# A change to a kernel

A Trainium2 kernel in raw Bass. Each change is traced through the code before it is run; then its result is given, and at the end why.

## The inputs

From the reference program:

~~~python
D_MODEL = 1024
BATCH = 1
SEQ = 512
DEPTH = 1
D_MIX = 2 * D_MODEL
SSD_INNER = D_MIX // 2
SSD_HEAD_DIM = 64
SSD_HEADS = SSD_INNER // SSD_HEAD_DIM
SSD_GROUPS = 2
SSD_HEADS_PER_GROUP = SSD_HEADS // SSD_GROUPS
SSD_STATE = 128
CONV_WIDTH = 4
CONV_DIM = SSD_INNER + 2 * SSD_GROUPS * SSD_STATE
CHUNK = 128
POOL_WINDOWS = (2, 4, 8, 16)
POOL_WIDTH = D_MIX - SSD_INNER
POOL_GROUP_DIM = POOL_WIDTH // len(POOL_WINDOWS)
IN_PROJ_DIM = SSD_INNER + CONV_DIM + SSD_HEADS + POOL_WIDTH
MEM_LEN = 256
XATTN_HEADS = 4
XATTN_HEAD_DIM = D_MODEL // XATTN_HEADS
D_FF = int(math.ceil((8 * D_MODEL / 3) / 256) * 256)
EPS = 1e-6
DEPTH_2 = 2
N_A_LAYERS = DEPTH_2 // 2
N_B_LAYERS = DEPTH_2 - N_A_LAYERS
HEAD_DIM = 64
SB_HEADS = D_MODEL // HEAD_DIM
NSA_HEADS = D_MODEL // HEAD_DIM
NSA_KV_GROUPS = 4
NSA_HPG = NSA_HEADS // NSA_KV_GROUPS
CMP_LEN = 32
CMP_STRIDE = 16
CMP_HIDDEN = 256
SEL_LEN = 64
SEL_TOPK = 16
WINDOW = 512
D_FF_2 = 4 * D_MODEL
ROPE_THETA = 500000.0
def setup_inputs(seed=0):
    out = dict(first_inputs(seed))
    for name, value in second_inputs(seed + 1).items():
        if name != "x":
            out[name + "_2"] = value
    return out
def setup_inputs(seed=0):
    import zlib
    import numpy as np
    out = dict(_drawn_inputs(seed))
    spreads = {}
    factors = {'conv_b': 2.851,
     'd_skip': 6.62,
     'ssd_norm': 4.462,
     'pool_scale': 4.826,
     'xattn_norm': 8.0,
     'mem_norm': 8.0,
     'ffn_norm': 4.197,
     'kv_norm_2': 8.0,
     'cmp_pos_2': 2.78,
     'nsa_gate_b_2': 7.194,
     'final_norm_2': 2.87}
    for name, (base, spread) in spreads.items():
        noise = np.random.default_rng([zlib.crc32(name.encode()), seed]).standard_normal(out[name].shape)
        drawn = base * np.exp(spread * noise) if base else spread * noise
        out[name] = __import__('jax').numpy.asarray(drawn.astype(out[name].dtype))
    for name, factor in factors.items():
        out[name] = (out[name] * factor).astype(out[name].dtype)
    return out
~~~

## The kernel

This version passes the check below. Parts that the changes do not touch are left out, as marked.

~~~python
import concourse.bass as bass
from concourse import mybir
import numpy as np
F = mybir.dt.float32
I32 = mybir.dt.int32
R = mybir.dt.float32r
BF = mybir.dt.bfloat16
ALU = mybir.AluOpType
ACT = mybir.ActivationFunctionType
AX = mybir.AxisListType
S, D, ML = 512, 1024, 256
NEG = -1.0e30
# ... lines 13 to 29 left out
def constants():
    c = np.zeros((128, NCONST), np.float32)
    def put(name, a):
        at, w = CONST[name]
# ... lines 34 to 46 left out
        at = CONST["CNT"][0] + 16 * n
# ... lines 48 to 51 left out
        at = CONST["NEGM"][0] + 32 * b
# ... lines 53 to 56 left out
    rs = np.zeros((128, S), np.float32)
# ... lines 58 to 69 left out
class Mark:
    def __init__(self, lane, sem, by=1):
        self.lane, self.sem, self.by, self.n, self.values, self.final = lane, sem, by, 0, {}, False
    def up(self, *key):
        self.n += self.by
        self.lane.last = (self.sem, self.n)
        if key:
            assert not self.final or self.values[key] == self.n, (self.sem.name, key)
            assert self.final or key not in self.values, (self.sem.name, key)
            self.values[key] = self.n
        return self.sem, self.by
    def name(self, *key):
        self.values[key] = self.n
    def at(self, *key):
        if not self.final:
            return self.sem, self.by
        return self.sem, self.values[key]
    def now(self):
        return self.sem, self.n
class Skipped:
    def then_inc(self, sem, by):
        return None
# ... lines 92 to 96 left out
    def wait_ge(self, sem, value):
        if self.seen.get(sem.name, 0) < value:
            self.seen[sem.name] = value
            if self.e is not None:
                self.e.wait_ge(sem, value)
# ... lines 102 to 115 left out
        self.reciprocal = e.reciprocal if e else self.skip
# ... lines 117 to 139 left out
    def next(self):
        b = self.bufs[self.i % len(self.bufs)]
        self.i += 1
        return b
# ... lines 144 to 146 left out
def program(nc, A, cols_d, const_d, out_d):
    NR, NH = 5, 4
# ... lines 149 to 155 left out
    def sb(name, shape, dt=F):
        t = nc.alloc_sbuf_tensor_at(name, shape, dt, offset=base[0])
        base[0] += size(shape, dt)
        assert base[0] <= limit, (name, base[0], limit)
        return t
# ... lines 161 to 163 left out
        def sb(self, name, shape, dt=F):
            t = nc.alloc_sbuf_tensor_at(f"{self.tag}_{name}", shape, dt, offset=self.at)
            self.at += size(shape, dt)
            assert self.at <= limit, (name, self.at, limit)
            return t
# ... lines 169 to 174 left out
    H = sb("H", [128, 8, S])
    RAW = [sb(f"raw{i}", [128, 1024]) for i in range(NR)]
# ... lines 177 to 179 left out
    X = Pair(sb("XH", [128, 8, S], R), sb("XL", [128, 8, S], R))
    RS0 = base[0]
    rs = sb("rs", [128, S])
    acc = Buf(sb("acc", [128, S]))
    sqr = Ring([Buf(sb(f"sq{i}", [128, S])) for i in range(2)])
    tmp = Ring([Buf(sb(f"tmp{i}", [128, S])) for i in range(4)])
# ... lines 186 to 189 left out
    PS = [Buf(nc.alloc_psum_tensor(f"ps{i}", [128, 512], F)) for i in range(8)]
# ... lines 191 to 197 left out
    w_in = [mark(s_, f"weights_in_{i}", 16) for i in range(NR)]
# ... lines 199 to 205 left out
    h_new, v_made = mark(v_, "h_new"), mark(v_, "dve_made")
    a_made, g_made = mark(a_, "act_made"), mark(g_, "pool_made")
    act_squared = mark(a_, "act_squared")
    proj, turned = mark(pe_, "projected"), mark(pe_, "turned")
    summed, scored, mixed = mark(pe_, "summed"), mark(pe_, "scored"), mark(pe_, "mixed")
    def col(name, k, n=1, p=128):
        at, _ = COLS[name]
        return cols[0:p, at + k:at + k + n]
    def con(name, p0=0, p1=128, a=0, b=None):
        at, w = CONST[name]
        return cst[p0:p1, at + a:at + (w if b is None else b)]
    use = {}
    def plan(buf, ev, *freed):
        assert ev not in use, ev
        use[ev] = (buf.t, buf.freed)
        buf.freed = list(freed)
    def take(e, ev):
        t, freed = use[ev]
        for m, key in freed:
            e.wait_ge(*m.at(*key))
        return t
    def got(ev):
        return use[ev][0]
# ... lines 229 to 232 left out
    RW, RI, U, UI, plain_units = [], {}, [], {}, set()
    raw_done = {}
    def raw(name, ap):
        RI[name] = len(RW)
# ... lines 237 to 239 left out
        UI[name] = len(U)
        U.append((kind, r, shape))
        return UI[name]
    def unit(name, ap, plain=False):
        r = raw(name, ap)
        q = operand(name, "unit", r, ap.shape[1:])
        if plain:
            plain_units.add(q)
        raw_done[r] = [(proj, ("unit", q))] if plain else [(w_lo, (q,))]
# ... lines 249 to 251 left out
        before = pairs_of.get("last")
# ... lines 253 to 256 left out
        raw_done[b] = [(w_lo, (q0,)), (g_made, ("wsum", name, 1))]
        raw_done[a] = [(w_lo, (q1,)), (g_made, ("wsum", name, 1))]
        pairs_of[name] = (a, b, q0, before)
        pairs_of["last"] = name
    def wcols(w, c0, n=128, r0=0, r1=None):
        v = w[r0:(r1 if r1 is not None else w.shape[0]), :].rearrange("(k p) n -> p k n", p=128)
        return v[:, :, c0:c0 + n]
# ... lines 264 to 344 left out
    for o in range(4):
        unit(f"nc{o}", wcols(nkv, 128 * o))
    for r in range(8):
        kind, o = r // 2 % 2, r % 2
        if r < 4:
            unit(f"nk{kind}{o}", wcols(nkv, 512 + 512 * kind + 128 * o))
        else:
            unit(f"nv{kind}{o}", wcols(nkv, 768 + 512 * kind, 256, 512 * o, 512 * o + 512))
# ... lines 353 to 360 stand in the diff
    mlp_units("n", 1)
    SU0 = PH0 + 65536
    SU = [Phase(SU0 + 4096 * i, "su").sb(f"s{i}", [128, 8, 128]) for i in range(2)]
    def shaped(t, i):
        k, n = U[i][2]
        return t[:, 0:k * n].rearrange("p (k n) -> p k n", k=k)
    def raw_tile(r):
        ap = RW[r]
        k, n = ap.shape[1:]
        return RAW[r % NR][:, 0:k * n].rearrange("p (k n) -> p k n", k=k)
    def wait_source(e, i):
# ... lines 372 to 374 left out
        else:
            e.wait_ge(*w_in[r % NR].at(r))
# ... lines 377 to 380 left out
        return raw_tile(r)[:, 1::2, :] if kind == "odd" else raw_tile(r)
    def sp_weight(e, r):
# ... lines 383 to 385 left out
        e.dma_start(raw_tile(r), RW[r]).then_inc(*w_in[r % NR].up(r))
    nexts = {}
    def act_weights(e, upto):
        for i in range(nexts["hi"], min(upto + 1, len(U))):
            nexts["hi"] = i + 1
            if i in plain_units:
                continue
            wait_source(e, i)
            if i >= NH:
                e.wait_ge(*proj.at("unit", i - NH))
            e.copy(shaped(WH[i % NH], i), source(i)).then_inc(*w_hi.up(i))
    def dve_weights(e, upto):
        for i in range(nexts["lo"], min(upto + 1, len(U))):
            nexts["lo"] = i + 1
            if i in plain_units:
                continue
            wait_source(e, i)
            e.wait_ge(*w_hi.at(i))
            e.tensor_tensor(shaped(WL[i % NH], i), source(i), shaped(WH[i % NH], i).bitcast(F),
                            ALU.subtract).then_inc(*w_lo.up(i))
    def pool_sums(e, name, turned):
        a, b, q0, before = pairs_of[name]
        ta, tb = raw_tile(a), raw_tile(b)
        e.wait_ge(*w_in[b % NR].at(b))
        if turned:
            e.wait_ge(*x_lo.at("t" + turned, 0))
        elif before:
            e.wait_ge(*w_lo.at(UI[before + ":12"]))
        e.tensor_tensor(SU[0][:, 0:4, :], tb[:, 0::2, :], tb[:, 1::2, :], ALU.add).then_inc(*g_made.up())
        e.wait_ge(*g_made.now())
        e.wait_ge(*w_in[a % NR].at(a))
        e.tensor_tensor(SU[0][:, 4:8, :], SU[0][:, 0:4, :], ta[:, 0::2, :], ALU.subtract).then_inc(
            *g_made.up("wsum", name, 0))
        if turned:
            e.wait_ge(*x_lo.at("t" + turned, 1))
# ... lines 421 to 426 left out
    def mm(e, out, a, b, start, stop):
        return e.matmul(out, a, b, start=start, stop=stop, skip_group_check=True)
    def project(e, name, x, tag, out, key, nk=8, c=0, k0=0, n=S, m=128):
        i = UI[name]
        e.wait_ge(*w_lo.at(i))
        wh, wl = shaped(WH[i % NH], i), shaped(WL[i % NH], i)
        for k in range(nk):
            e.wait_ge(*x_lo.at(tag, k0 + k))
            xh, xl = x.hi[:, k0 + k, 0:n], x.lo[:, k0 + k, 0:n]
            mm(e, out, wh[:, k, c:c + m], xh, k == 0, False)
            mm(e, out, wh[:, k, c:c + m], xl, False, False)
            f = mm(e, out, wl[:, k, c:c + m], xh, False, k == nk - 1)
        f.then_inc(*proj.up(*key))
        if not proj.final:
            proj.name("unit", i)
    def act_hi(e, x, tag, k, src, scale=None, n=S):
        if scale is None:
            e.copy(x.hi[:, k, 0:n], src).then_inc(*x_hi.up(tag, k))
        else:
            e.activation(x.hi[:, k, 0:n], src, ACT.Copy, scale=scale).then_inc(*x_hi.up(tag, k))
    def dve_lo(e, x, tag, k, src, scale=None, n=S):
        hi, lo = x.hi[:, k, 0:n], x.lo[:, k, 0:n]
        e.wait_ge(*x_hi.at(tag, k))
        if scale is None:
            e.tensor_tensor(lo, src, hi.bitcast(F), ALU.subtract).then_inc(*x_lo.up(tag, k))
        else:
            e.scalar_tensor_tensor(lo, src, scale, hi.bitcast(F), ALU.mult, ALU.subtract).then_inc(*x_lo.up(tag, k))
    def turns(e, out, blocks):
        for o, p, src, ident in blocks:
            f = e.transpose(out[0:p, o:o + src.shape[0]], src, ident)
        return f
# ... lines 458 to 485 left out
    def act_square(e, n, k, src):
        e.activation(square_of(e, n, k)[:, :], src, ACT.Square).then_inc(*act_squared.up(n, k))
    def pool_add(e, n, k, squared):
        if k and not lone(n, k):
# ... lines 490 to 494 left out
            e.tensor_tensor(a[:, :], a[:, :], got(("sq", n, k))[:, :], ALU.add).then_inc(*g_made.up("acc", n, k))
# ... lines 496 to 512 left out
    def act_root(e, n):
        e.wait_ge(*summed.at(n))
        e.activation(std(n), got(("sum", n))[:, 0:4], ACT.Sqrt, bias=EPS[norm_eps[n]],
                     scale=1.0 / 1024).then_inc(*a_made.up("root", n))
    def dve_inv(e, n):
        e.wait_ge(*a_made.at("root", n))
        e.reciprocal(inv(n), std(n)).then_inc(*v_made.up("inv", n))
    def dve_diag(e, n):
        d = take(e, ("diag", n))
        e.wait_ge(*v_made.at("inv", n))
        e.tensor_tensor(d[:, :].rearrange("p (i c) -> p i c", i=4), con("I").unsqueeze(1).to_broadcast([128, 4, 128]),
                        inv(n).unsqueeze(2).to_broadcast([128, 4, 128]), ALU.mult).then_inc(*v_made.up("diag", n))
# ... lines 525 to 530 left out
    def act_rs(e, n, readers):
# ... lines 532 to 534 left out
        e.copy(rs[:, :], got(("spread", n))[:, :]).then_inc(*a_made.up("rs", n))
    def scaled(e, n, dst, bank, p=128):
        e.wait_ge(*a_made.at("rs", n))
        return e.tensor_tensor(dst, bank[0:p, :], rs[0:p, :], ALU.mult)
    def add_h(e, ver, was, o, src):
        e.wait_ge(*h_new.at(was, o))
        e.tensor_tensor(H[:, o, :], H[:, o, :], src, ALU.add).then_inc(*h_new.up(ver, o))
# ... lines 542 to 548 left out
        at = CONST[name][0] - CONST["TRI"][0]
# ... lines 550 to 555 left out
    def act_start(e):
# ... lines 557 to 559 left out
        for k in range(8):
            if k % 2 == 0:
                e.wait_ge(*turned.at("x", k + 1))
# ... lines 563 to 578 left out
    def pe_start(e):
        e.wait_ge(*eye_in.at(0))
        for k in range(8):
# ... lines 582 to 584 left out
            f.then_inc(*turned.up("x", k))
    def dve_start(e):
# ... lines 587 to 590 left out
        for k in range(8):
            for c in {0: (0, 2), 2: (4,), 4: (6,)}.get(k, ()):
                e.wait_ge(*turned.at("x", c))
# ... lines 594 to 603 left out
        e.tensor_copy(Ib[:, :], con("I"))
# ... lines 605 to 608 left out
        e.tensor_tensor(g12, col("first", 0, 8), col("ng", 0, 8), ALU.mult).then_inc(*v_made.up("const"))
        e.wait_ge(*v_made.at("const"))
    ph = Phase(PH0, "mx")
# ... lines 612 to 627 left out
    sums = Ring([Buf(early.sb(f"s{i}", [128, 528])) for i in range(4)])
# ... lines 629 to 732 left out
        tmp.i = 0
# ... lines 734 to 746 left out
    def pe_mix_late(e, n):
        kind, *a = JM[n]
        if kind == "dt":
            t = take(e, ("dtT",))
            e.wait_ge(*v_made.at("scaled", n))
            src = got(("dts",))
            f = turns(e, t, [(16 * i, 128, src[0:16, 128 * i:128 * i + 128], con("I", 0, 16, 0, 16)) for i in range(4)])
            f.then_inc(*turned.up("dt"))
        elif kind == "xbc":
# ... lines 756 to 764 left out
            else:
                src = bc[:, k - 8, :] if k >= 8 else xsf[:, k, :]
# ... lines 767 to 845 left out
        e.activation(tcol(5), tcol(5), ACT.Exp, scale=-1.0).then_inc(*a_made.up("eabs"))
# ... lines 847 to 951 left out
        bank = got(("mix", n))
# ... lines 953 to 956 left out
        elif kind in ("v", "xbc"):
# ... lines 958 to 1027 left out
    def dve_mix_late(e, n):
        kind, *a = JM[n]
        if kind == "v":
            k = a[0]
            w = 2 << (k // 2)
            src, t = got(("vsum", k)), got(("pad", n))
# ... lines 1034 to 1042 left out
        elif kind == "xbc":
            k = a[0]
            t = got(("turn", n))
            if k < 8:
# ... lines 1047 to 1049 left out
                src = t[:, :].rearrange("p (c j d) -> p c j d", c=4, j=2)
# ... lines 1051 to 1108 left out
        e.tensor_tensor(sel[:, 0, :], con("I", 0, 48, 0, 16), con("I", 0, 48, 16, 32), ALU.add).then_inc(*v_made.up())
        e.wait_ge(*v_made.now())
        e.tensor_tensor(sel[:, 0, :], sel[:, 0, :], con("I", 0, 48, 32, 48), ALU.add).then_inc(*v_made.up())
# ... lines 1112 to 1165 left out
    def pool_mix(e):
        e.wait_ge(*v_made.at("pads"))
        for k in range(8):
            src, step = got(("pad", k + 1)), 1
# ... lines 1170 to 1172 left out
            for n in range(k // 2 + 1):
# ... lines 1174 to 1181 left out
                src, step = d, 2 * step
# ... lines 1183 to 1206 left out
    mst = Phase(PH0 + 92672, "mm").sb("mst", [128, 8])
    mt = Phase(PH0 + 4 * 8 * S * 4 + 8192, "mm").sb("mt", [128, 2, D])
# ... lines 1209 to 1241 left out
    def act_mix_out(e):
        fence(e, "heads")
        for o in range(8):
# ... lines 1245 to 1257 left out
            if o == 2:
# ... lines 1259 to 1266 left out
                e.activation(mst[:, 4:6], mst[:, 4:6], ACT.Sqrt, bias=EPS[1e-6],
                             scale=1.0 / 1024).then_inc(*a_made.up("memroot"))
# ... lines 1269 to 1312 left out
    ph = Phase(PH0 + 2 * 4 * 8 * S + 2 * 4 * 8 * ML, "xa")
# ... lines 1314 to 1346 left out
    def act_tokens(e, tag, dst, width, nt, scale=None):
        for t in range(nt):
            e.wait_ge(*proj.at("tok", tag, t))
            src = got(("tok", tag, t))[:, 0:width]
# ... lines 1351 to 1645 left out
    tiles = Ring([Buf(pht.sb(f"up{i}", [128, S])) for i in range(4)])
# ... lines 1647 to 1664 left out
        e.tensor_tensor(t[3], b2[0], t[1], ALU.subtract).then_inc(*g_made.up("turned", tag, j))
# ... lines 1666 to 1710 left out
                    plan(tiles.next(), (self.tag, "up", c + m), (x_lo, (f"{self.tag}{g}", c + m - self.c0(g))))
# ... lines 1712 to 1714 left out
        def plan(self, late):
            for n, (kind, g, c) in enumerate(self.jobs):
                if self.paired(n):
                    plan(psr.next(), (self.tag, "A", n), (v_made, (self.tag, "sum_b", n)))
                    plan(psr.next(), (self.tag, "C", n), (v_made, (self.tag, "sum_a", n)))
                else:
                    freed = (h_new, (f"{self.tag}{g}", c)) if kind == "down" else (v_made, (self.tag, n))
                    plan(psr.next(), (self.tag, n), freed)
                if n == 1:
                    plan_spread(self.norm)
                if n >= 1:
                    self.plan_evict(n - 1)
                if late and n >= 3 and self.jobs[n - 3][:2] == ("down", self.last):
                    late(self.jobs[n - 3][2])
            if late:
                for k in (5, 6, 7):
                    late(k)
# ... lines 1732 to 1837 left out
        def act(self, e, before, after, late=None):
# ... lines 1839 to 1923 left out
        def dve(self, e, before, after, late=None):
# ... lines 1925 to 1988 left out
    ph = Phase(XAT, "st")
# ... lines 1990 to 1992 left out
    ph = Phase(PH0 + 32768, "st")
# ... lines 1994 to 2003 left out
    after = [(mixed, ("spread", "one"))]
# ... lines 2005 to 2173 left out
    def act_stick(e):
# ... lines 2175 to 2178 left out
        e.activation(std("one"), s[:, 0, :], ACT.Sqrt, bias=EPS[1e-6], scale=1.0 / 1024).then_inc(
            *a_made.up("root", "one"))
        e.wait_ge(*v_made.at("root", "st"))
        e.activation(std("st"), std("one"), ACT.Sqrt, bias=EPS[1e-5], scale=1.0 / 1024).then_inc(
# ... lines 2183 to 2192 left out
        e.copy(rs1[:, :], got(("spread", "one"))[:, :]).then_inc(*a_made.up("rs", "one"))
        e.preload_act_table_set("natural_log_exp_and_others")
        def weights_of(n):
# ... lines 2196 to 2198 left out
            for m in range(2):
                e.wait_ge(*scored.at("cum" if m else "cum0", n))
                e.activation(L[:, m, 0:wd[j]], got(("sk", n, m))[:, 0:wd[j]], ACT.Exp).then_inc(*a_made.up("sw", n, m))
        for n in range(-1, NST + 3):
# ... lines 2203 to 2209 left out
            if 0 <= n < NST:
                c, j = ST[n]
                L = got(("L", n))
                for part in parts(n):
                    e.wait_ge(*v_made.at("abs", n, heads_of(part)[-1]))
                    e.activation(L[:, part, 0:wd[j]], L[:, part, 0:wd[j]], ACT.Exp, scale=-1.0).then_inc(
# ... lines 2216 to 2220 left out
            if 4 <= n < 12:
# ... lines 2222 to 2224 left out
                e.activation(H[:, k, :], H[:, k, :], ACT.Copy, scale=col("first", k)).then_inc(*a_made.up("first", k))
# ... lines 2226 to 2243 left out
    def dve_stick_abs(e, n):
        L, w = take(e, ("L", n)), wd[ST[n][1]]
        for m in range(2):
            e.wait_ge(*scored.at("z", n, m))
            e.tensor_scalar(L[:, m, 0:w].bitcast(I32), got(("sk", n, m))[:, 0:w].bitcast(I32), 0x7FFFFFFF, None,
                            ALU.bitwise_and).then_inc(*v_made.up("abs", n, m))
    def dve_stick_terms(e, n):
        L, w = got(("L", n)), wd[ST[n][1]]
        for m in range(2):
            e.wait_ge(*a_made.at("ln", n, m if len(parts(n)) == 2 else 0))
            e.scalar_tensor_tensor(L[:, m, 0:w], got(("sk", n, m))[:, 0:w], 0.0, L[:, m, 0:w], ALU.max,
                                   ALU.add).then_inc(*v_made.up("sp", n, m))
# ... lines 2256 to 2271 left out
    def pool_stick_sum(e, n):
# ... lines 2273 to 2279 left out
        e.tensor_tensor(f[:, :, :], L[:, :, 128:wd[j]], hi.bitcast(F), ALU.add).then_inc(*g_made.up())
        e.wait_ge(*g_made.now())
        e.tensor_tensor(f[:, :, :], f[:, :, :], lo.bitcast(F), ALU.add).then_inc(*g_made.up("sum", n))
        e.wait_ge(*g_made.at("sum", n))
        e.tensor_scalar(sum_parts(n)[0], f[:, :, :], 1.0, 0.0, ALU.mult, ALU.add).then_inc(*g_made.up("hi_sum", n))
    def dve_stick_qk(e, o):
        b, t = o % 8, got(("sqk", o))
        e.wait_ge(*proj.at("sqk", o))
        e.wait_ge(*a_made.at("rs", "st"))
# ... lines 2289 to 2293 left out
    def dve_stick(e):
# ... lines 2295 to 2298 left out
        e.reciprocal(inv("one"), std("one")).then_inc(*v_made.up("inv", "one"))
        e.wait_ge(*v_made.at("inv", "one"))
        e.tensor_tensor(std("one"), s[:, 1, :], inv("one"), ALU.mult).then_inc(*v_made.up())
        e.wait_ge(*v_made.now())
        e.tensor_tensor(std("one"), std("one"), inv("one"), ALU.mult).then_inc(*v_made.up("root", "st"))
        e.wait_ge(*a_made.at("root2", "st"))
        e.reciprocal(inv("st"), std("st")).then_inc(*v_made.up())
        e.wait_ge(*v_made.now())
# ... lines 2307 to 2336 left out
        def add(o):
            e.wait_ge(*proj.at("soo", o))
            e.wait_ge(*g_made.at("fe", o))
            e.tensor_tensor(H[:, o, :], H[:, o, :], got(("soo", o))[:, :], ALU.add).then_inc(*h_new.up("st", o))
# ... lines 2341 to 2353 left out
    def pool_stick(e):
        for n in range(NST):
            L, hi = got(("L", n)), take(e, ("Lh", n))
            for part in parts(n):
                e.wait_ge(*v_made.at("sp", n, heads_of(part)[-1]))
                e.tensor_scalar(own(hi, n, part), blocks(L, n, part), 1.0, 0.0, ALU.mult, ALU.add).then_inc(
# ... lines 2360 to 2362 left out
            if 4 <= n < 12:
                k = n - 4
                e.wait_ge(*a_made.at("first", k))
                e.wait_ge(*a_made.at("rs", "one"))
# ... lines 2367 to 2378 left out
    fn = Ffn("n", [4] * 8, "n", X, PH0, "ns", [(v_made, ("nq", 7))])
    ph = Phase(PH0 + 8 * S * 8, "ns")
    X2 = ph.sb("x2", [128, 2, 4, 512])
    pkh, pkl = Phase(PH0 + 8 * S * 8, "nk"), Phase(ph.at, "nk")
    kd = [Pair(pkh.sb(f"{w}h", [128, 4, S], R), pkl.sb(f"{w}l", [128, 4, S], R)) for w in ("ks", "kw")]
    ph = Phase(pkl.at, "ns")
    vs = [ph.sb("vs", [128, 4, 256]), ph.sb("vw", [128, 4, 256])]
    gat = ph.sb("gat", [128, 4, 48])
    kc = ph.sb("kc", [128, 4, 31])
    vc = ph.sb("vc", [128, 4, 64])
    cmpw = ph.sb("cmpw", [128, 4, 64])
    cp0 = [Buf(ph.sb(f"cp{m}", [128, S])) for m in range(2)]
    r3 = ph.at
    rope = ph.sb("rope", [128, 2, S])
    w2 = ph.sb("w2", [128, 2, 2, 2, 64])
    hdn = ph.sb("hdn", [128, 2, 2, 4, 32])
    cm = Ring([Buf(ph.sb(f"cw{i}", [128, 124])) for i in range(6)])
    RCt, RSt = rope[:, 0, :], rope[:, 1, :]
    phx = Phase(XAT, "nt")
    pt4 = [phx.sb(f"pts{n}", [128, 13, 128]) for n in range(4)]
    late = [Buf(pt4[2 + m][:, 0:4, :].rearrange("p a t -> p (a t)"), (proj, ("nq", 7))) for m in range(2)]
    npts = [Ring([Buf(pt4[0], (proj, ("nq", 7))),
                  Buf(pt4[2], (proj, ("nq", 7)), (scored, ("cq", 7)), (v_made, ("rot", "q", 7)))]),
            Ring([Buf(pt4[1], (proj, ("nq", 7))), Buf(pt4[3], (proj, ("nq", 7)), (x_lo, ("qr", 7)))])]
    cp1 = [Buf(phx.sb(f"cp{m}", [128, S]), (proj, ("nq", 7))) for m in range(2)]
# ... lines 2404 to 2408 left out
    swap = Ring([Buf(t, (v_made, ("swap_zero",))) for t in swaps])
    tmp10 = Ring(beyond + over + [tmp.bufs[i] for i in (0, 3, 1, 2)])
    five5 = Ring(PS[0:5])
    scr, ptr = Ring(PS[0:4]), Ring(PS[4:6])
    NS = [(c, i, kind) for c in range(8) for kind in range(2) for i in (3, 2, 1, 0)]
# ... lines 2414 to 2422 stand in the diff
        return proj if n % 4 == 3 else mixed
    def plan_rotate(key):
        last = key == ("q", 7)
        plan(swap.next(), ("rb", *key), (g_made, ("rot", *key)))
        if key[0] == "q":
            plan(late[1] if last else tmp.next(), ("ra", *key), (x_lo, ("qr", key[1])))
    def plan_query(o):
        plan_rotate(("q", o))
        if o % 4 == 0:
            for m in range(2):
                plan(PS[5 + o // 4 + m], ("cz", o // 4, m), (v_made, ("cz", o // 4, m)))
    def plan_nsa():
# ... lines 2435 to 2440 left out
        for r in range(8):
            if r < 4:
                plan(five5.next(), ("nkv", 4 + r), (v_made, ("nk", *NK[r])))
                plan(tmp.next(), ("nk", *NK[r]), (x_lo, ("kd", *NK[r], 3)))
            elif r % 2 == 0:
                for t in range(4):
                    plan(five5.next(), ("tok", f"nv{r // 2 - 2}", t), (a_made, ("tok", f"nv{r // 2 - 2}", t)))
            if r % 4 == 0:
                for m in range(2):
                    plan(PS[5 + m], ("c1", r // 4, m), (a_made, ("gelu", r // 4, m)))
            for n in range(4 * r + 6, min(4 * r + 10, 32)):
# ... lines 2452 to 2469 stand in the diff
        for cc, m in CM:
            plan((cp1 if cc else cp0)[m], ("cp", cc, m), (turned, ("cp", m, cc)))
        for n in range(NN + 8):
            if n < NN:
                plan(sm.next(), ("nm", n), (g_made, ("np", n, 1)))
                for m in range(2):
                    plan(scr.next(), ("nz", n, m), (a_made, ("nz", n, m)))
                    plan(tmp10.next(), ("np", n, m), (turned, ("np", n)))
# ... lines 2478 to 2510 left out
    def sp_swap(e, key):
        src, made = rotate_src(key)
        b, m = take(e, ("rb", *key)), swapped_in(key)
        e.wait_ge(*v_made.at(*made))
        for r in (0, 64):
            e.dma_start(b[r:r + 8, :], src[r + 8:r + 16, :]).then_inc(*m.up())
            f = e.dma_start(b[r + 8:r + 16, :], src[r:r + 8, :])
            f.then_inc(*(m.up(*key) if r else m.up()))
    def dve_rotate(e, key):
        b = got(("rb", *key))
        if key[0] == "q":
            take(e, ("ra", *key))
        e.wait_ge(*swapped_in(key).at(*key))
        e.wait_ge(*cmp_in.at("all"))
        e.tensor_tensor(rotate_sum(key), rotate_src(key)[0], RCt, ALU.mult)
        e.tensor_tensor(b[:, :], b[:, :], RSt, ALU.mult).then_inc(*v_made.up("rot", *key))
    def pool_rotate(e, key):
        t = rotate_sum(key)
        e.wait_ge(*v_made.at("rot", *key))
        e.tensor_tensor(t, t, got(("rb", *key))[:, :], ALU.add).then_inc(*g_made.up("rot", *key))
        if key[0] == "q":
            if key[1] == 0:
                e.wait_ge(*proj.at("tok", "nv1", 3))
            e.wait_ge(*g_made.at("rot", *key))
            e.tensor_scalar(XB.hi[:, key[1], :], t, 0.125, 0.0, ALU.mult, ALU.add).then_inc(*g_made.up("qr", key[1]))
    def dve_queries(e, o):
        e.wait_ge(*g_made.at("qr", o))
        e.scalar_tensor_tensor(XB.lo[:, o, :], rotate_sum(("q", o)), 0.125, XB.hi[:, o, :].bitcast(F), ALU.mult,
                               ALU.subtract).then_inc(*x_lo.up("qr", o))
    def act_keys(e, kind, o):
        t = got(("nk", kind, o))
        e.wait_ge(*g_made.at("rot", "k", kind, o))
# ... lines 2543 to 2557 left out
    def pe_cmp_scores(e, c):
        cc, at = c // 4, 32 * (c % 4)
        q = got(("q", c))
        e.wait_ge(*v_made.at("kc"))
        e.wait_ge(*v_made.at("nq", c))
        bk = [take(e, ("cz", cc, m)) if c % 4 == 0 else got(("cz", cc, m)) for m in range(2)]
        for i in range(4):
            for m in range(2):
                f = mm(e, bk[m][:, 128 * i + at:128 * i + at + 31], q[64 * m:64 * m + 64, 128 * i:128 * i + 128],
                       kc[64 * m:64 * m + 64, c // 2, :], c % 4 == 0 and i == 0, False)
        f.then_inc(*scored.up("cq", c))
        if c % 4 == 3:
            for m in range(2):
                for i in range(4):
                    f = mm(e, by_head(bk[m])[:, 4 * i:4 * i + 4, :], Ib[:, :],
                           maskb[:, 3, 32 * i:32 * i + 32].unsqueeze(1).to_broadcast([128, 4, 32]), False, i == 3)
                f.then_inc(*scored.up("cz", cc, m))
    def pe_cmp_turn(e, cc):
        for m in range(2):
# ... lines 2577 to 2579 left out
            f.then_inc(*turned.up("cp", m, cc))
    def pe_nsa_scores(e, n):
# ... lines 2582 to 2586 left out
        k, at = kd[kind], slice(128 * i, 128 * i + 128)
# ... lines 2588 to 2591 left out
        for m in range(2):
            mm(e, bk[m][:, N - 128:N], Ib[:, :], maskb[:, 1, :], False, True).then_inc(*scored.up("nz", n, m))
    def pe_nsa_turn(e, n):
        i = NS[n][1]
        for m in range(2):
# ... lines 2597 to 2599 left out
            f.then_inc(*(turned.up("np", n) if m else turned.up("np0", n)))
# ... lines 2601 to 2636 left out
    def pe_last_query(e, half):
# ... lines 2638 to 2645 left out
        if half:
            f.then_inc(*proj.up("nq", 7))
            if not proj.final:
                proj.name("unit", i)
    def pe_compress(e, r):
# ... lines 2651 to 2653 left out
        e.wait_ge(*w_in[j % NR].at(j))
# ... lines 2655 to 2663 left out
    def pe_compress_out(e):
# ... lines 2665 to 2669 left out
                   hdn[:, 0, m, :, 0:31], m == 0, m == 1)
        f.then_inc(*mixed.up("kc"))
        t = take(e, ("vc",))
        for g in range(4):
            for m in range(2):
                for r in range(0, 128, 32):
# ... lines 2676 to 2681 stand in the diff
            project(e, f"nc{n}", XB, "kv", t[:, :], ("nkv", n))
            if n == 0:
                pe_sum(e, "ns")
            if n == 1:
                pe_spread(e, "ns")
        for r in range(8):
            if r < 4:
                t = take(e, ("nkv", 4 + r))
                project(e, kv_unit(r), XB, "kv", t[:, :], ("nkv", 4 + r))
# ... lines 2691 to 2715 stand in the diff
                pe_nsa_turn(e, n - 4)
            if n in TURN_AT:
                pe_cmp_turn(e, TURN_AT[n])
            if n >= 8:
                pe_nsa_values(e, n - 8)
        pe_.end("heads_ns")
        for o in range(8):
            t = take(e, ("noo", o))
            project(e, f"no{o}", XB, "no", t[:, :], ("noo", o))
        pe_.end("ns")
    def turned_blocks(n, m):
        return got(("npt", n, m))[:, 0:128 * (NS[n][1] + 1)].rearrange("p (j t) -> p j t", t=128)
    def act_nsa_copy(e, n):
        i = NS[n][1]
        d = take(e, ("npts", n // 4, 0)) if n % 4 == 0 else got(("npts", n // 4, 0))
        e.wait_ge(*turned.at("np0", n))
# ... lines 2732 to 2744 left out
    def act_cmp_exp(e, cc, m):
        p = got(("cp", cc, m))
        e.wait_ge(*v_made.at("cz", cc, m))
        e.activation(p[:, :], p[:, :], ACT.Exp, scale=0.125).then_inc(*a_made.up("ce", cc, m))
    def act_nsa(e):
# ... lines 2750 to 2759 left out
        for r in range(8):
# ... lines 2761 to 2765 left out
            for n in range(done, min(4 * r + 6, 32)):
                act_window(e, n)
            done = min(4 * r + 6, 32)
            if r in (4, 5):
                act_keys(e, *NK[r - 4])
            if r == 5:
# ... lines 2772 to 2787 stand in the diff
        for n in range(NN + 9):
            if n == 0:
                act_weights(e, UI["nq7"] + 2)
            if 4 <= n < NN + 4:
                act_nsa_copy(e, n - 4)
# ... lines 2793 to 2801 left out
            if n in TURN_AT:
                cc = TURN_AT[n]
                e.wait_ge(*turned.at("cp", 0, cc))
# ... lines 2805 to 2810 left out
        for o in range(8):
            act_weights(e, UI[f"no{o}"] + 2)
            if o >= 1:
                e.wait_ge(*h_new.at("ns", o - 1))
# ... lines 2815 to 2817 left out
        e.wait_ge(*h_new.at("ns", 7))
# ... lines 2819 to 2822 left out
    def dve_cmp_max(e, cc, m):
        t, p, w = by_head(got(("cz", cc, m))), by_head(take(e, ("cp", cc, m))), cmpw[:, 2 * cc + m, :]
        e.wait_ge(*scored.at("cz", cc, m))
        e.tensor_reduce(w[:, 0:16], t, AX.X, ALU.max).then_inc(*v_made.up())
        e.wait_ge(*v_made.now())
        e.tensor_tensor(p, t, w[:, 0:16].unsqueeze(2).to_broadcast([128, 16, 32]), ALU.subtract).then_inc(
            *v_made.up("cz", cc, m))
    def dve_cmp_gate(e, cc, m):
        p, w = by_head(got(("cp", cc, m))), cmpw[:, 2 * cc + m, :]
        e.wait_ge(*a_made.at("ce", cc, m))
        e.tensor_reduce(w[:, 16:32], p, AX.X, ALU.add).then_inc(*v_made.up())
        e.wait_ge(*v_made.now())
        e.reciprocal(w[:, 32:48], w[:, 16:32]).then_inc(*v_made.up())
        e.wait_ge(*v_made.now())
        e.tensor_tensor(w[:, 48:64].rearrange("p (i c) -> p i c", i=4), w[:, 32:48].rearrange("p (i c) -> p i c", i=4),
                        gat[:, :, 8 * cc + m:8 * cc + 8:2], ALU.mult).then_inc(*v_made.up("cg", cc, m))
    def pool_cmp(e, cc, m):
        p, w = by_head(got(("cp", cc, m))), cmpw[:, 2 * cc + m, :]
        e.wait_ge(*v_made.at("cg", cc, m))
        e.tensor_tensor(p, p, w[:, 48:64].unsqueeze(2).to_broadcast([128, 16, 32]), ALU.mult).then_inc(
            *g_made.up("cp", cc, m))
    def dve_nsa_scores(e, n):
        w, N = take(e, ("nm", n)), 128 * (NS[n][1] + 1)
        for m in range(2):
            e.wait_ge(*scored.at("nz", n, m))
            f = e.tensor_reduce(w[:, 2 + m:3 + m], got(("nz", n, m))[:, 0:N], AX.X, ALU.max, negate=True)
        f.then_inc(*v_made.up("nmax", n))
    def dve_nsa_gates(e, n):
        c, i, kind = NS[n]
        w, at = got(("nm", n)), 16 * (1 + kind) + 2 * c
        e.wait_ge(*a_made.at("nz", n, 1))
        e.reciprocal(w[:, 6:8], w[:, 4:6]).then_inc(*v_made.up())
        e.wait_ge(*v_made.now())
        e.tensor_tensor(w[:, 8:10], w[:, 6:8], gat[:, i, at:at + 2], ALU.mult).then_inc(*v_made.up("ng", n))
    def pool_nsa_scale(e, n):
        w, N = got(("nm", n)), 128 * (NS[n][1] + 1)
        e.wait_ge(*v_made.at("ng", n))
        for m in range(2):
            p = got(("np", n, m))
            e.tensor_tensor(p[:, 0:N], p[:, 0:N], w[:, 8 + m:9 + m].to_broadcast([128, N]), ALU.mult).then_inc(
                *g_made.up("np", n, m))
    def dve_nsa_copy(e, n):
        i = NS[n][1]
        d = take(e, ("npts", n // 4, 1)) if n % 4 == 0 else got(("npts", n // 4, 1))
        e.wait_ge(*turned.at("np", n))
        e.tensor_copy(d[:, i:4 * i + 1:3, :], turned_blocks(n, 1)).then_inc(*v_made.up("npt", n, 1))
    def dve_nsa(e):
# ... lines 2870 to 2872 left out
        def leave(n):
            bank = got(("nkv", n))
            e.wait_ge(*proj.at("nkv", n))
            if n < 4:
                c, g0 = n // 2, 2 * (n % 2)
                e.wait_ge(*a_made.at("rs", "ns"))
# ... lines 2879 to 2884 left out
            else:
                t = take(e, ("nk", *NK[n - 4]))
                scaled(e, "ns", t[:, :], bank).then_inc(*v_made.up("nk", *NK[n - 4]))
        def query(o):
            t = take(e, ("q", o))
            e.wait_ge(*proj.at("nq", o))
            scaled(e, "ns", t[:, :], got(("nq", o))).then_inc(*v_made.up("nq", o))
# ... lines 2892 to 2903 left out
        for r in range(8):
            if r < 5:
                leave(3 + r)
            dve_weights(e, UI[kv_unit(r)] + 2)
            if r < 4:
                queries_in(4 + r)
            if 2 <= r < 6:
# ... lines 2911 to 2920 stand in the diff
                    *v_made.up("kc"))
                e.wait_ge(*mixed.at("vc"))
                e.tensor_copy(vc[:, :, :], got(("vc",))[:, 0:256].rearrange("p (g n) -> p g n", g=4)).then_inc(
# ... lines 2924 to 2949 stand in the diff
            if n == 2:
                query(7)
# ... lines 2952 to 2963 stand in the diff
                e.memset(ptc[:, :, 0:31], 0.0).then_inc(*v_made.up("ptz"))
            if n == 5:
                dve_rotate(e, ("q", 7))
            if n == 7:
                dve_queries(e, 7)
            if n in MAX_AT:
                dve_cmp_max(e, 1, MAX_AT[n])
            if n in GATE_AT:
                dve_cmp_gate(e, *GATE_AT[n])
            if n in TURN_AT:
                cc = TURN_AT[n]
                e.wait_ge(*turned.at("cp", 1, cc))
# ... lines 2976 to 2983 left out
        def add(o):
            e.wait_ge(*proj.at("noo", o))
            e.wait_ge(*act_squared.at("ns", o))
            e.wait_ge(*x_lo.at("nq", o))
            e.wait_ge(*x_lo.at("kv", o))
            add_h(e, "ns", "m7", o, got(("noo", o))[:, :])
        def low(o):
            e.wait_ge(*h_new.at("ns", o))
            dve_lo(e, X, "n", o, H[:, o, :], col("ng", 24 + o))
        for o in range(8):
            dve_weights(e, UI[f"no{o}"] + 2)
            if o >= 1:
                add(o - 1)
            if o >= 2:
                low(o - 2)
        add(7)
        low(6)
        low(7)
        v_.end("ns")
    def pool_nsa(e):
# ... lines 3004 to 3011 stand in the diff
                pool_rotate(e, ("q", 7))
            if n in GATE_AT:
                pool_cmp(e, *GATE_AT[n])
        g_.end("heads_ns")
        fence(e, "heads_ns")
# ... lines 3017 to 3027 left out
    def act_last(e, k):
        e.activation(hg[:, k, :], H[:, k, :], ACT.Copy, scale=col("final", k)).then_inc(*a_made.up("hg", k))
# ... lines 3030 to 3032 left out
    def pe_late(e, k):
        t = take(e, ("ht", k))
        e.wait_ge(*a_made.at("hg", k))
        turns(e, t, [(128 * i, 128, hg[:, k, 128 * i:128 * i + 128], con("I")) for i in range(4)]).then_inc(
            *turned.up("h", k))
    def act_late(e, k):
        if k % 2 == 0:
            e.wait_ge(*turned.at("h", k))
            e.copy(ot[:, :, 128 * k:128 * k + 128], got(("ht", k))[:, :].rearrange("p (i c) -> p i c", i=4)).then_inc(
                *a_made.up("ht", k))
    def dve_late(e, k):
        if k % 2:
            e.wait_ge(*turned.at("h", k))
            e.tensor_copy(ot[:, :, 128 * k:128 * k + 128],
                          got(("ht", k))[:, :].rearrange("p (i c) -> p i c", i=4)).then_inc(*v_made.up("ht", k))
    def act_final(e):
# ... lines 3049 to 3052 left out
        for i in range(4):
            e.activation(ot[:, i, 0:512], ot[:, i, 0:512], ACT.Copy, scale=inv("end")[:, i:i + 1]).then_inc(
# ... lines 3055 to 3102 left out
    def scalar_program(e):
# ... lines 3104 to 3111 left out
        fn.act(e, "ns", act_last, act_late)
        act_final(e)
    def pool_program(e):
        pool_mix(e)
        pool_xattn(e)
        ff.pool(e, "st")
        pool_stick(e)
        fm.pool(e, "ns")
# ... lines 3120 to 3126 stand in the diff
            sp_start(e, n)
        for i in range(len(RW)):
            if i == 2:
                sp_constants(e)
            if i == RI["z7"] + 3 + NR:
                e.wait_ge(*v_made.at("y", 7))
                e.dma_start(mt[:, :, :], A["mem"][0].rearrange("(i p) d -> p i d", p=128)).then_inc(*mem_in.up(0))
            if i == RI["nc0"] + 2 + NR:
# ... lines 3135 to 3169 left out
        at, w = COLS[name]
# ... lines 3171 to 3184 left out
    put("gate_b", np.tile(np.asarray(a["nsa_gate_b_2"]).reshape(1, 48), (128, 1)))
# ... lines 3186 to 3198 left out
~~~

## The check

Each version is built for the chip and then run in the instruction-level simulator with its race detector on. The run must end, and the outputs must be finite and agree with the reference within bounds. A version can fail by a data race, a semaphore race, a deadlock, NaN or inf, wrong values, a read of memory that it has not written, or a refusal by the build. The simulator fills memory that was never written with NaN and refuses most reads of bytes that still belong to an earlier tile.

## Change 1, to the kernel above

~~~diff
--- before.py
+++ after.py
@@ -353,8 +353,9 @@
         unit(f"c1{r // 4}{r % 4}", wcols(A["cmp_w1_2"][r // 4], 0, 256, 512 * (r % 4), 512 * (r % 4) + 512), plain=True)
     nq = A["nsa_w_q_2"][0]
     for o in range(8):
-        if o == 7:
-            unit("ng", wcols(nq, 1024, 48))
+        if o == 4:
+            unit("ng", wcols(nq, 1008, 64), plain=True)
+            raw_done[RI["ng"]] = [(v_made, ("ngw",))]
         unit(f"nq{o}", wcols(nq, 128 * o))
     for o in range(8):
         unit(f"no{o}", wcols(A["nsa_w_o_2"][0], 128 * o))
@@ -2414,9 +2415,12 @@
     NN = len(NS)
     CM = [(cc, m) for cc in range(2) for m in range(2)]
     NK = [(kind, o) for kind in range(2) for o in range(2)]
+    NQ = [0, 1, 2, 3, 8, 4, 5, 6]
     TURN_AT = {5: 0, 17: 1}
     MAX_AT = {6: 0, 9: 1}
-    GATE_AT = {1: (0, 0), 2: (0, 1), 11: (1, 0), 13: (1, 1)}
+    GATE_AT = {11: (1, 0), 13: (1, 1)}
+    def query_unit(o):
+        return "ng" if o == 8 else f"nq{o}"
     def kv_unit(r):
         return "nk%d%d" % NK[r] if r < 4 else "nv%d%d" % NK[r - 4]
     def c1_done(n):
@@ -2452,18 +2456,22 @@
                 plan(cm.next(), ("cw", n), (c1_done(n), ("c1", n)))
             if 1 <= r < 5:
                 plan_rotate(("k", *NK[r - 1]))
-        for o in range(7):
-            plan(five5.next(), ("nq", o), (v_made, ("nq", o)))
-            plan(tmp.next(), ("q", o), (scored, ("cq", o)), (v_made, ("rot", "q", o)))
+        for t, o in enumerate(NQ):
+            plan({5: PS[2], 6: PS[3]}[o] if o in (5, 6) else five5.next(), ("nq", o), (v_made, ("nq", o)))
+            if o == 3:
+                plan(sqr.next(), ("ngw",), (proj, ("nq", 8)))
+            if o == 8:
+                plan(sqr.next(), ("ng",), (turned, ("ng",)))
+            else:
+                plan(tmp.next(), ("q", o), (scored, ("cq", o)), (v_made, ("rot", "q", o)))
             if o == 0:
                 plan(five5.next(), ("kc",), (v_made, ("kc",)))
                 plan(five5.next(), ("vc",), (v_made, ("vc",)))
+            elif NQ[t - 1] == 8:
+                plan(five5.next(), ("ngT",), (v_made, ("gate",)))
             else:
-                plan_query(o - 1)
-        plan(five5.next(), ("nq", 8), (v_made, ("nq", 8)))
-        plan(tmp.next(), ("ng",), (turned, ("ng",)))
+                plan_query(NQ[t - 1])
         plan_query(6)
-        plan(five5.next(), ("ngT",), (v_made, ("gate",)))
         plan(PS[4], ("nq", 7), (v_made, ("nq", 7)))
         plan(late[0], ("q", 7), (scored, ("cq", 7)), (v_made, ("rot", "q", 7)))
         plan_query(7)
@@ -2676,6 +2684,30 @@
                     f = mm(e, t[r:r + 32, 64 * g:64 * g + 64], hdn[:, 1, m, g, :], w2[:, 1, m, 0, :],
                            g == 0 and m == 0, m == 1)
         f.then_inc(*mixed.up("vc"))
+    def pe_gates(e):
+        i, t, w = UI["ng"], take(e, ("nq", 8)), gate_weights()
+        e.wait_ge(*v_made.at("ngw"))
+        for k in range(0, 8, 2):
+            for odd in range(2):
+                f = mm(e, t[64 * odd:64 * odd + 64, :], w[:, k + odd, :], H[:, k + odd, :], k == 0, k == 6)
+        f.then_inc(*proj.up("nq", 8))
+        if not proj.final:
+            proj.name("unit", i)
+    def gate_weights():
+        return got(("ngw",))[:, :].rearrange("p (k n) -> p k n", k=8)
+    def dve_gate_weights(e):
+        r, t = RI["ng"], take(e, ("ngw",))
+        e.wait_ge(*w_in[r % NR].at(r))
+        e.tensor_tensor(t[:, :].rearrange("p (k n) -> p k n", k=8), RAW[r % NR][:, 0:512].rearrange("p (k n) -> p k n", k=8),
+                        col("ng", 16, 8).unsqueeze(2).to_broadcast([128, 8, 64]), ALU.mult).then_inc(*v_made.up("ngw"))
+    def pe_gates_turn(e):
+        t, src = take(e, ("ngT",)), got(("ng",))
+        e.wait_ge(*v_made.at("nq", 8))
+        for r in (0, 64):
+            for i in range(4):
+                f = mm(e, t[:, 48 * i:48 * i + 48], src[r:r + 64, 128 * i:128 * i + 128], con("I", r, r + 64, r + 16, r + 64),
+                       r == 0 and i == 0, r == 64)
+        f.then_inc(*turned.up("ng"))
     def pe_nsa(e):
         for n in range(4):
             t = take(e, ("nkv", n))
@@ -2691,25 +2723,24 @@
             else:
                 pe_nsa_tokens(e, *NK[r - 4])
             pe_compress(e, r)
-        for o in range(7):
-            t = take(e, ("nq", o))
-            project(e, f"nq{o}", X, "nq", t[:, :], ("nq", o))
+        for t, o in enumerate(NQ):
+            if o == 8:
+                pe_gates(e)
+            else:
+                project(e, f"nq{o}", X, "nq", take(e, ("nq", o))[:, :], ("nq", o))
             if o == 0:
                 pe_compress_out(e)
+            elif NQ[t - 1] == 8:
+                pe_gates_turn(e)
             else:
-                pe_cmp_scores(e, o - 1)
-        t = take(e, ("nq", 8))
-        project(e, "ng", X, "nq", t[0:48, :], ("nq", 8), m=48)
-        pe_cmp_scores(e, 6)
-        t, src = take(e, ("ngT",)), got(("ng",))
-        e.wait_ge(*v_made.at("nq", 8))
-        turns(e, t, [(48 * i, 128, src[0:48, 128 * i:128 * i + 128], con("I", 0, 48, 0, 48))
-                     for i in range(4)]).then_inc(*turned.up("ng"))
+                pe_cmp_scores(e, NQ[t - 1])
         for n in range(NN + 8):
             if n < NN:
                 pe_nsa_scores(e, n)
             if n < 2:
                 pe_last_query(e, n)
+            if n == 0:
+                pe_cmp_scores(e, 6)
             if n == 2:
                 pe_cmp_scores(e, 7)
             if 4 <= n < NN + 4:
@@ -2772,16 +2803,15 @@
                 act_tokens(e, "nv0", lambda t: vs[0][:, t, :], 256, 4, inv("ns"))
         act_tokens(e, "nv1", lambda t: vs[1][:, t, :], 256, 4, inv("ns"))
         act_gelu(e, 1)
-        for o in range(7):
-            act_weights(e, UI[f"nq{o}"] + 2)
+        for o in NQ:
+            act_weights(e, UI[query_unit(o)] + 2)
             if o < 2:
                 act_keys(e, *NK[2 + o])
-            if o == 6:
+            if o == 5:
                 for m in range(2):
                     act_cmp_exp(e, 0, m)
-        act_weights(e, UI["ng"] + 2)
-        e.wait_ge(*v_made.at("gate"))
-        e.activation(gat[:, :, :], gat[:, :, :], ACT.Exp, scale=-1.0).then_inc(*a_made.up("gate"))
+                e.wait_ge(*v_made.at("gate"))
+                e.activation(gat[:, :, :], gat[:, :, :], ACT.Exp, scale=-1.0).then_inc(*a_made.up("gate"))
         def out(c):
             e.wait_ge(*mixed.at("nv", 8 * c + 7))
             act_hi(e, XB, "no", c, got(("no", c))[:, :])
@@ -2911,10 +2941,26 @@
                 dve_rotate(e, ("k", *NK[r - 2]))
             if r in (5, 6):
                 dve_keys(e, *NK[r - 5])
-        for o in range(7):
-            if o:
-                query(o - 1)
-            dve_weights(e, UI[f"nq{o}"] + 2)
+        def gates_in():
+            t = take(e, ("ng",))
+            e.wait_ge(*proj.at("nq", 8))
+            e.wait_ge(*a_made.at("rs", "ns"))
+            scaled(e, "ns", t[:, :], got(("nq", 8))).then_inc(*v_made.up("nq", 8))
+        def gates_sum():
+            e.wait_ge(*turned.at("ng"))
+            e.tensor_tensor(gat[:, :, :], got(("ngT",))[:, 0:192].rearrange("p (i c) -> p i c", i=4),
+                            col("gate_b", 0, 48).unsqueeze(1).to_broadcast([128, 4, 48]), ALU.add).then_inc(
+                *v_made.up("gate"))
+        def gates_out():
+            e.wait_ge(*a_made.at("gate"))
+            e.tensor_scalar(gat[:, :, :], gat[:, :, :], 1.0, None, ALU.add).then_inc(*v_made.up())
+            e.wait_ge(*v_made.now())
+            e.reciprocal(gat[:, :, :], gat[:, :, :]).then_inc(*v_made.up("gates"))
+            e.wait_ge(*v_made.at("gates"))
+        for t, o in enumerate(NQ):
+            if t:
+                gates_in() if NQ[t - 1] == 8 else query(NQ[t - 1])
+            dve_weights(e, UI[query_unit(o)] + 2)
             if o == 1:
                 e.wait_ge(*mixed.at("kc"))
                 e.tensor_copy(kc[:, :, :], got(("kc",))[:, 0:124].rearrange("p (g n) -> p g n", g=4)).then_inc(
@@ -2924,26 +2970,24 @@
                     *v_made.up("vc"))
             if o < 2:
                 dve_keys(e, *NK[2 + o])
-            if o == 5:
+            if o == 4:
                 for m in range(2):
                     dve_cmp_max(e, 0, m)
-            if o >= 2:
-                dve_rotate(e, ("q", o - 2))
-            if o >= 3:
-                dve_queries(e, o - 3)
+            if t >= 2 and NQ[t - 2] != 8:
+                dve_rotate(e, ("q", NQ[t - 2]))
+            if t >= 3 and NQ[t - 3] != 8:
+                dve_queries(e, NQ[t - 3])
+            if o == 2:
+                dve_gate_weights(e)
+            if o == 5:
+                gates_sum()
+            if o == 6:
+                gates_out()
+                for m in range(2):
+                    dve_cmp_gate(e, 0, m)
         query(6)
-        dve_weights(e, UI["ng"] + 2)
         dve_rotate(e, ("q", 5))
         dve_queries(e, 4)
-        t = take(e, ("ng",))
-        e.wait_ge(*proj.at("nq", 8))
-        scaled(e, "ns", t[0:48, :], got(("nq", 8)), 48).then_inc(*v_made.up("nq", 8))
-        dve_rotate(e, ("q", 6))
-        dve_queries(e, 5)
-        e.wait_ge(*turned.at("ng"))
-        e.tensor_tensor(gat[:, :, :], got(("ngT",))[:, 0:192].rearrange("p (i c) -> p i c", i=4),
-                        col("gate_b", 0, 48).unsqueeze(1).to_broadcast([128, 4, 48]), ALU.add).then_inc(
-            *v_made.up("gate"))
         def out(c):
             dve_lo(e, XB, "no", c, got(("no", c))[:, :])
         for n in range(NN + 9):
@@ -2952,12 +2996,11 @@
             if n < NN:
                 dve_nsa_scores(e, n)
             if n == 0:
-                e.wait_ge(*a_made.at("gate"))
-                e.tensor_scalar(gat[:, :, :], gat[:, :, :], 1.0, None, ALU.add).then_inc(*v_made.up())
-                e.wait_ge(*v_made.now())
-                e.reciprocal(gat[:, :, :], gat[:, :, :]).then_inc(*v_made.up("gates"))
+                dve_weights(e, UI["nq7"] + 2)
+                dve_rotate(e, ("q", 6))
+                dve_queries(e, 5)
+            if n == 1:
                 dve_queries(e, 6)
-                dve_weights(e, UI["nq7"] + 2)
             if 4 <= n < NN + 4:
                 dve_nsa_copy(e, n - 4)
             if n == 3:
@@ -3004,8 +3047,12 @@
         fence(e, "m")
         for kind, o in NK:
             pool_rotate(e, ("k", kind, o))
-        for o in range(7):
+        for o in range(6):
             pool_rotate(e, ("q", o))
+            if o == 4:
+                for m in range(2):
+                    pool_cmp(e, 0, m)
+        pool_rotate(e, ("q", 6))
         for n in range(NN):
             pool_nsa_scale(e, n)
             if n == 5:
@@ -3120,7 +3167,7 @@
         pool_nsa(e)
         fn.pool(e, "end")
     SWAP_AT = {RI[kv_unit(r + 1)] + 2 + NR: ("k", *NK[r]) for r in range(4)}
-    SWAP_AT.update({RI[f"nq{o + 1}" if o < 6 else "ng"] + 2 + NR: ("q", o) for o in range(7)})
+    SWAP_AT.update({RI[query_unit(b)] + 2 + NR: ("q", a) for a, b in zip(NQ, NQ[1:] + [7]) if a != 8})
     SWAP_AT[RI["nq7"] + 3 + NR] = ("q", 7)
     def sync_program(e):
         for n in range(4):
~~~

### Trace

1. Hunks in order.
- Units: "ng" moves from before `nq7` to before `nq4`, becomes columns 1008..1071, plain, with `raw_done` on `("ngw",)`.
- Tables: `NQ = [0,1,2,3,8,4,5,6]`, `GATE_AT` loses (0,0) and (0,1), `query_unit` is new.
- Plans: `nq5`/`nq6` go to PS[2]/PS[3]; `ngw` and `ng` take `sqr` buffers; `ngT` comes after `nq4`.
- PE: `pe_gates`, `pe_gates_turn`, new loop order, `pe_cmp_scores(6)` at n=0.
- ACT: weights follow `NQ`; the gate Exp is at o=5.
- DVE: gate helpers, new trip order, `rotate 6`/`queries 5` at n=0, `queries 6` at n=1.
- Pool: `pool_cmp(0,m)` after q4.
- SP: `SWAP_AT` keys follow `NQ`.

2. Shapes of the gate product. Is the slice inside the weight? The old unit read 48 columns from 1024, so the width reaches 1072, and 1008+64 = 1072. The raw tile is 8*64 = 512 columns of 1024; `ngw` is [128,512], exactly 8*64. `pe_gates` puts even k in partitions 0..63 and odd k in 64..127 of one bank. Each half starts at k=0 and stops at k=6. By the Trainium skill's PSUM page a start clears the bank only in the quadrants written, so the odd start leaves quadrants 0 and 1 alone. Different column tiles may share a bank. All 128 partitions are written before `scaled` reads them.

3. Do the values equal the old gates? The weight is multiplied by `col("ng", 16, 8)` per (partition, k), and the raw H is then scaled by `rs`. The lines that make X "nq" are left out; `low` uses offset 24 for the next norm and `g12` uses 0, which fits four blocks of eight with 16 for this one. The turn uses identity rows r..r+63 and columns r+16..r+63, 48 wide. Thus output j is src[16+j] + src[80+j], gate column 1024+j summed over even and odd k. That is right.

4. Does `pe_gates` read the right H? `project` of nq0 waits for every `x_lo ("nq", k)`, made from finished H. `add` overwrites H only after `proj ("noo", o)`, a later PE count, and matmuls complete in order. The read is ordered on both sides.

5. The turn's accumulation. For r=0 four matmuls run, start only at i=0; columns 48..191 find clear bits and overwrite. For r=64 all four add. The arithmetic is right. However, r=0 uses rows 0..63 and r=64 uses rows 64..127, so two row tiles write one bank, all quadrants, with no wait between. The Trainium skill's PSUM page says different row tiles writing one bank × quadrant at once raise a collision at four or more fp32 columns. Passing code such as `pe_cmp_scores` puts m=0 and m=1 in separate banks. The last r=0 matmul (i=3) and the first r=64 one (i=0) are adjacent. This is a real exposure on the chip. Whether the simulator's detector treats same-queue matmuls as concurrent is not shown; it stays open.

6. Raw ring. Let y = RI[nq3]; ng=y+1, nq4..nq7 = y+2..y+5, no0=y+6. DVE at t=2 waits `w_in` of y+1, whose slot was held by y-4, the last c1 unit, consumed before NQ. The reload y+6 waits `("ngw",)`, signalled at t=2. The override matches the only reader of the raw tile, `dve_gate_weights`.

7. WH/WL ring, NH=4, unit nq3=x, ng=x+1. nq6=x+4 waits for proj of nq3; nq7=x+5 waits for `("unit", ng)`. Is that name set? `pe_gates` calls `proj.name("unit", i)` after its increment. Closed. ACT reaches nq7 at o=5, after PE ran gates at t=4.

8. Swaps. q0 is at y+5: weight y+4 needs w_lo of nq2, made at t=0; DVE rotates q0 at t=2. q2 is at y+7: weight y+6 needs `ngw` (t=2), rotate at t=4. q4 is at y+10: y+9 needs nq6 lo (t=5), rotate at t=7. q6 is at y+12: y+11 needs no0 lo (t=7); even weight y+12 needs only no1 lo, done at n=0 just before the rotate. q7 is at y+13, rotated at n=5. All eight keys are distinct, and none waits on a later trip.

9. Banks. `plan` chains by buffer, so any ring phase is safe if plan and PE order agree. From a: nq0 a, kc a+1, vc a+2, nq1 a+3, nq2 a+4, nq3 a, nq8 a+1, nq4 a+2, ngT a+3; then nq5 PS[2], nq6 PS[3]. PE takes them in that same order. nq7 on PS[4] follows all of these. The exact phase rests on omitted plans, but every holder is released by DVE or ACT work no later than the needed trip.

10. The `tmp` ring of four: q0 b0, q1 b1, ra0 b2, q2 b3, ra1 b0, q3 b1, ra2 b2, ra3 b3, q4 b0, q5 b1, ra4 b2, q6 b3, ra5 b0, ra6 b1. ra3 at t=5 needs cq2 and rot q2 (t=4). query(4) at t=6 needs qr1 (t=4). query(5) at t=7 needs cq3 and rot q3 (t=5). ra4 at t=7 needs qr2 (t=5). ra5 after the loop needs cq4 (PE t=6). ra6 at n=0 needs cq5 and rot q5. No take waits forward.

11. Cross-engine cycle around the gates. DVE t=5 `gates_in` makes nq8; PE t=5 projects nq4 (lo made at t=3) and turns; DVE t=6 `gates_sum`; ACT o=5 Exp, after nq7 hi, which DVE t=6 needs first; DVE t=7 `gates_out` and `dve_cmp_gate`, whose `ce` ACT made before the gate Exp. `pool_cmp` waits `cg` after releasing qr4. Pool then does q5, and q6 when DVE n=0 rotates it. DVE `queries 5` at n=0 needs Pool q5 only. No cycle.

12. The removed waits. The gate add, +1 and reciprocal keep their waits in the helpers, the Exp keeps its own in `act_nsa`, and `gates_out` ends in a wait on `gates` before `dve_cmp_gate` reads `gat`. `nm` gates come later on the same engine. `pe_cmp_scores(6)` at n=0 waits `nq 6`, from `query(6)` before the n loop; q6 is freed by it, and the np jobs reach `tmp` buffers later.

13. The `sqr` buffers. `ngw` is freed by proj nq8, `ng` by `turned ("ng",)`, both attached to the last reader. Any alias of `sqr` in lines 2404 to 2408 is left out and cannot be judged.

14. Weighing. Ordering, rings, slots and arithmetic close. The riskiest new accesses are the raw H read, closed by `x_lo` and `proj ("noo", o)`, and the turn's two row tiles in one bank, which only a detector modelling row tiles would report. The forecast is a pass, with a bank conflict as the main alternative.

Verdict before the run: it passes the check (chance of passing: 73 in 100).

### Result

The version failed with a data race.

~~~text
PsumBankConflict: PSUM bank conflict (core 0): PE WRITE(ps4) and the earlier PE WRITE(ps4) both use PSUM bank 4, partitions 0-31, and nothing orders them: the earlier instruction is PE instruction #8570 and engine PE is only synchronized with PE instructions through #8526. PSUM collision: two Tensor Engine matmuls from different row tiles (stationary operands at SBUF partitions 0 and 64, tiling mode 64x128) write the same PSUM bank quadrant (partitions 0-127 and 0-127) without ordering. The PE array runs different row tiles of one tiling mode concurrently; on trn2 this is NRT error 1004 (PSUM_COLLISION) at 4 or more fp32 columns per matmul and silently wrong sums at 1-2 columns.
Prior Instruction I-9939 :  PE Matmult out=[dt.float32@ps4_set+144:[[512, 128], [1, 48]]] in=[dt.float32@cst_50_set+16:[[704, 64], [1, 48]], dt.float32@sq1_74_set+384:[[512, 64], [1, 128]]] start_tensor_calc=False stop_tensor_calc=False tile_size=(64, 128) tile_position=(0, 0) 
Current Instruction I-9940 :  PE Matmult out=[dt.float32@ps4_set:[[512, 128], [1, 48]]] in=[dt.float32@cst_50_set+45136:[[704, 64], [1, 48]], dt.float32@sq1_74_set+32768:[[512, 64], [1, 128]]] start_tensor_calc=False stop_tensor_calc=True tile_size=(64, 128) tile_position=(64, 0) 
~~~

## Trying a fix

Step 5 found this: I-9939 is the r=0, i=3 product at offset 144 and I-9940 the r=64, i=0 one at offset 0, row tiles 0 and 64 both in `ps4`. Whole-partition operands with both identity slices remove the row tiles without a wait.

~~~diff
--- before.py
+++ after.py
@@ -2706,5 +2706,5 @@
         for r in (0, 64):
             for i in range(4):
-                f = mm(e, t[:, 48 * i:48 * i + 48], src[r:r + 64, 128 * i:128 * i + 128], con("I", r, r + 64, r + 16, r + 64),
+                f = mm(e, t[:, 48 * i:48 * i + 48], src[:, 128 * i:128 * i + 128], con("I", 0, 128, r + 16, r + 64),
                        r == 0 and i == 0, r == 64)
         f.then_inc(*turned.up("ng"))
~~~

Identity columns 16..63 select `src[16+j]` and columns 80..127 select `src[80+j]`, so the sum is unchanged. Every product spans 128 rows, so one row tile writes the bank and queue order suffices. The extra rows meet zeros and are finite, since `scaled` writes all 128 partitions. No count or slot changes. The remaining risk is a later fault that this one hid, likely in the moved `sqr` or `tmp` slots or left-out readers. Chance of passing: 79 in 100.

The patched version passed the check.

The pass confirms that the two row tiles in one bank were the fault. The patch cures it: one row tile writes `t` and issue order suffices, with no wait added. It keeps the whole change; no other printed place needs the same edit. The pass does not rule out a fault outside what the check models (the patched version was not run on a chip). The forecast's "left-out readers" was a guess.

## Why change 1 failed

The rule is in the message and on the Trainium skill's PSUM page: different row tiles of one tiling mode may not write one bank × quadrant at once, and software must order them. Issue order does not, and disjoint columns do not help. Before the change, `turns` read only `src[0:48, ...]`, a single row tile.

A chip would meet this fault too: 48 columns is above the four at which that page gives error 1004 (this kernel was not run on one).

The trace in hindsight. Step 5 found the exact pair, "The last r=0 matmul (i=3) and the first r=64 one (i=0) are adjacent", and cited the right rule. It then left the fault open because "Whether the simulator's detector treats same-queue matmuls as concurrent is not shown". That discounted a hazard which a skill page states for two TensorE writes.

Step 14 went wrong from there: it wrote "Ordering, rings, slots and arithmetic close" against step 5 and forecast a pass. The printed code already showed one bank `t`, two values of `r` as contraction start, 48 columns, and no wait inside either loop.

Step 2 holds: `pe_gates` contracts all 128 partitions and splits only its output, so those are column tiles. Step 3 holds too: the patched version keeps the sum src[16+j] + src[80+j] and passed. Step 9 agrees with the message: ngT on ps4 gives a = 1. No second fault showed.

To carry over. When two matmuls use different row tiles of one tiling mode, because their operands start at different partitions (here 0 and 64, both 64x128), whether or not they belong to one sum, check that they do not write one PSUM bank and quadrant without a wait or an explicit drain between them, even on one queue and at disjoint columns. If they do, treat it as a fault, not as an open risk.
